# A change to a kernel

A Trainium2 kernel in raw Bass. Each change is traced through the code before it is run; then its result is given, and at the end why.

## The inputs

From the reference program:

~~~python
D_MODEL = 1024
BATCH = 1
SEQ = 512
DEPTH = 2
DEC_BATCH = 1
DEC_SEQ = 64
PAST_LEN = 512
CHUNK = 64
Q_BLOCK = 128
EPS = 1e-6
D_RNN = D_MODEL
LRU_BLOCKS = 16
LRU_BLOCK_W = D_RNN // LRU_BLOCKS
CONV_W = 4
LRU_C = 8.0
N_HEADS = 16
NOPE_DIM = 64
ROPE_DIM = 32
QK_DIM = NOPE_DIM + ROPE_DIM
V_DIM = D_MODEL // N_HEADS
Q_LORA = 384
KV_LORA = 256
ROPE_BASE = 10000.0
N_MEM = 256
MEM_HEADS = 4
MEM_HEAD_DIM = D_MODEL // MEM_HEADS
D_FF = 2816
N_EXPERTS = 8
TOP_K = 2
EXPERT_FF = 1024
N_DENSE = (DEPTH + 1) // 2
N_MOE = DEPTH // 2
SPLIT_POINTS = (D_RNN, 2 * D_RNN, 2 * D_RNN + Q_LORA, 2 * D_RNN + Q_LORA + KV_LORA,
                2 * D_RNN + Q_LORA + KV_LORA + ROPE_DIM, 2 * D_RNN + Q_LORA + KV_LORA + ROPE_DIM + D_MODEL)
IN_COLS = 2 * D_RNN + Q_LORA + KV_LORA + ROPE_DIM + 2 * D_MODEL
kernel_name = 'hybrid_rglru_mla_stream_step'
~~~

The reference program's inputs, by name, type and shape:

~~~text
x_prompt: float32 [1, 512, 1024]
x_sample: float32 [1, 64, 1024]
cache_ckv: float32 [2, 1, 512, 256]
cache_krope: float32 [2, 1, 512, 32]
cache_mem_k: float32 [2, 1, 256, 4, 256]
cache_mem_v: float32 [2, 1, 256, 4, 256]
state_lru: float32 [2, 1, 1024]
state_conv: float32 [2, 1, 3, 1024]
mem_prompt: float32 [1, 256, 1024]
norm_mix: float32 [2, 1024]
w_in: float32 [2, 1024, 4768]
conv_w: float32 [2, 4, 1024]
conv_b: float32 [2, 1024]
lru_wa: float32 [2, 16, 64, 64]
lru_ba: float32 [2, 1024]
lru_wi: float32 [2, 16, 64, 64]
lru_bi: float32 [2, 1024]
lru_lambda: float32 [2, 1024]
q_lat_norm: float32 [2, 384]
w_uq: float32 [2, 384, 1536]
kv_lat_norm: float32 [2, 256]
w_uk: float32 [2, 256, 1024]
w_uv: float32 [2, 256, 1024]
q_head_norm: float32 [2, 96]
k_head_norm: float32 [2, 96]
w_out: float32 [2, 1024, 1024]
norm_mem: float32 [2, 1024]
mem_in_norm: float32 [2, 1024]
w_mq: float32 [2, 1024, 1024]
w_mk: float32 [2, 1024, 1024]
w_mv: float32 [2, 1024, 1024]
w_mo: float32 [2, 1024, 1024]
mq_head_norm: float32 [2, 256]
mk_head_norm: float32 [2, 256]
norm_ffn: float32 [2, 1024]
ffn_w1: float32 [1, 1024, 2816]
ffn_w3: float32 [1, 1024, 2816]
ffn_w2: float32 [1, 2816, 1024]
moe_router: float32 [1, 1024, 8]
moe_router_b: float32 [1, 8]
moe_w1: float32 [1, 8, 1024, 1024]
moe_w3: float32 [1, 8, 1024, 1024]
moe_w2: float32 [1, 8, 1024, 1024]
~~~

## The kernel

This version passes the check below. Parts that the changes do not touch are left out, as marked.

~~~python
from contextlib import ExitStack
import concourse.bass as bass
from concourse import mybir
F32 = mybir.dt.float32
F32R = mybir.dt.float32r
I32 = mybir.dt.int32
U32 = mybir.dt.uint32
ALU = mybir.AluOpType
ACT = mybir.ActivationFunctionType
AX_X = mybir.AxisListType.X
P = 128
D = 1024
C = D // P
# ... lines 14 to 26 left out
BLOCKS = 16
RING = 6
SPLITS = 3
LATE = BLOCKS - 2
# ... lines 31 to 67 left out
    def n(self):
        return self.at()
    def slot(self, ring):
        assert self.i is None or self.per % ring == 0, (self.per, ring)
        return (self.k - 1) % ring
    def use(self, ring, each):
        v = ((self.k - 1) // ring + 1) * each
        return v if self.i is None else self.i * (self.per // ring * each) + v
PER = {
    ('mix', 'pe'): dict(unit=4, acc=8, xc_lo=1, tp=8),
    ('att', 'pe'): dict(q_lo=4, acc=18, v_lo=2, tp=40, p01=4, q_sq=4, p23=4, ka=2, unit=2),
    ('out', 'pe'): dict(unit=2, acc=4),
    ('mem', 'pe'): dict(unit=6, acc=16, mk=2, mc_in=2, tp=12, mq_sq=4, mq_lo=2, pm=2, pms=2),
    ('dense', 'pe'): dict(unit=12, acc=24, hidden=4),
    ('mix', 'act'): dict(acc=8, unit=4, xc=1, g_z=1, tp=8, g_gelu=1, lru_w=1),
    ('att', 'act'): dict(acc=18, s_max=8, tp=40, unit=2, mix_sum=2, v_lo=2),
    ('out', 'act'): dict(acc=4, unit=2),
    ('mem', 'act'): dict(unit=6, acc=16, mc_in=2, tp=12, s_max=4, mem_place=2),
    ('dense', 'act'): dict(acc=24, unit=12, f_hid=4),
    ('mix', 'dve'): dict(acc=8, dve_step=14, unit=4, bd_hi=1, xc_hi=1, g_sq=1, g_th=1, gatt=1, tp=8, lru_t=2, lru_a=2, lru_sqrt=1, grec=1),
    ('att', 'dve'): dict(acc=18, dve_step=84, p_exp=8, tp=40, k_sum=2, q_sq=4, q_hi=4, tp_hi=28, unit=2, mix_hi=2),
    ('out', 'dve'): dict(acc=4, unit=2, x_hi=4, x_sq=4, sq_sum=4),
    ('mem', 'dve'): dict(unit=6, acc=16, mem_place=2, mk_sq=4, dve_step=48, vm_hi=4, mq_hi=4, tp=12, tp_hi=10, p_exp=4, acc_hi=4),
    ('dense', 'dve'): dict(acc=24, unit=12, f_th=4, dve_step=4, f_hi=4, hidden=4),
}
def expert_units():
    up = lambda b: [(b, w, pair) for pair in range(4) for w in ("moe_w1", "moe_w3")]
    down = lambda b: [(b, "moe_w2", pair) for pair in range(4)]
# ... lines 96 to 104 stand in the diff
    return sum(raw_place(k) == raw_place(n) for k in range(n)) + 1
def raw_before(n):
    return max((k for k in range(n) if raw_place(k) == raw_place(n)), default=None)
# ... lines 108 to 114 stand in the diff
    return ap.rearrange("p (c n) -> p c n", n=UW)
def stream_step_kernel(nc, ins, outs):
    ctx = ExitStack()
    with ctx:
        top = [(nc.sbuf_base + 31) // 32 * 32]
        def at(name, shape, dt, offset):
            return nc.alloc_sbuf_tensor_at(name, shape, dt, offset=offset)
        def nbytes(shape):
            n = 4
            for k in shape[1:]:
                n *= k
            return (n + 31) // 32 * 32
        def fixed(name, shape, dt=F32):
            t = at(name, shape, dt, top[0])
            top[0] += nbytes(shape)
            return t
        X = fixed("X", [P, C, T])
        RAW0 = top[0]
        RAW = fixed("RAW", [P, 2, UNIT])
        WH = fixed("WH", [P, 2, UNIT], F32R)
        WL = fixed("WL", [P, 2, UNIT], F32R)
        VF = lambda kt, n, r=P: RAW[0:r, kt // 6, UA + kt % 6 * P:UA + (kt % 6 + n) * P]
        PT = fixed("PT", [P, C, DEPTH * ROWS])
        ident = fixed("ident", [P, P])
        ones = fixed("ones", [P, P])
        MK = fixed("MK", [1, 2 * P], F32R)
        SQ = fixed("SQ", [P, T])
        SQT = fixed("SQT", [P, T])
# ... lines 143 to 147 left out
        LAM = fixed("LAM", [P, C, 8])
# ... lines 149 to 161 left out
            def put(name, shape, dt=F32):
                t = at(name, shape, dt, o[0])
                o[0] += nbytes(shape)
                assert o[0] <= end, (name, o[0], end)
                ends[name] = o[0]
                return t
            return put
        put = region(A0, B0)
        XH, XL = put("XH", [P, C, T], F32R), put("XL", [P, C, T], F32R)
        put = region(B0, W0)
        YH, YL = put("YH", [P, C, T], F32R), put("YL", [P, C, T], F32R)
        put = region(B0, W0)
        REC, TGA = put("REC", [P, C, T]), put("TGA", [P, C, T])
        put = region(B0, W0)
        TOK = put("TOK", [P, TT, D])
        put = region(W0)
        PST = put("PST", [DEPTH * ROWS, D])
        put = region(W0)
# ... lines 180 to 190 left out
        put = region(W0)
# ... lines 192 to 198 left out
        put = region(A0, B0)
# ... lines 200 to 202 left out
        put = region(rest)
# ... lines 204 to 209 left out
        put = region(A0, B0)
# ... lines 211 to 216 left out
        put = region(W0)
        MTH, MTL = put("MTH", [P, C, N_MEM], F32R), put("MTL", [P, C, N_MEM], F32R)
        GMK = put("GMK", [P, MEM_D])
        QF = put("QF", [P, 2, T])
        PM = at("PM", [P, 4, N_MEM], F32, ends["GMK"])
        VMH, VML = put("VMH", [P, 2, 2, MEM_D], F32R), put("VML", [P, 2, 2, MEM_D], F32R)
        KMH, KML = put("KMH", [P, 2, 2, N_MEM], F32R), put("KML", [P, 2, 2, N_MEM], F32R)
        QMH, QML = put("QMH", [P, 2, T], F32R), put("QML", [P, 2, T], F32R)
        MEM = at("MEM", [P, 2, D], F32, ends["QML"])
        MC = at("MC", [P, 2, 2, MEM_D], F32, ends["QML"])
        MF = at("MF", [P, 2, MEM_D], F32, ends["QML"] + nbytes([P, 4, MEM_D]))
        MV = at("MV", [P, 2, MEM_D], F32, ends["QML"] + nbytes([P, 6, MEM_D]))
        PMH, PML = put("PMH", [P, 2, T], F32R), put("PML", [P, 2, T], F32R)
        put = region(W0)
        H1 = put("H1", [P, 2, T])
        TH = put("TH", [P, 2, T])
        GR = put("GR", [P, T])
        SO = [put("SO0", [8, D])]
        put = region(A0, B0)
        XG = put("XG", [P, C, T])
        put = region(A0, B0)
        WH3, WL3 = put("WH3", [P, UNIT], F32R), put("WL3", [P, UNIT], F32R)
        SELT = [put("SELT0", [P, T], F32R)]
        put = region(W0)
        XN_AT = W0
        XN = put("XN", [P, TT, D])
        LT = put("LT", [P, P])
        XB_AT = ends["LT"]
        XB = put("XB", [P, 2, D])
# ... lines 246 to 253 stand in the diff
        RB = put("RB", [P, EXPERTS])
        IOT = put("IOT", [P, P])
        LG = put("LG", [P, 6, TT, EXPERTS])
        LI = put("LI", [P, TT, EXPERTS], U32)
        MR = put("MR", [P, TT + 1, EXPERTS])
        RANK = put("RANK", [P, TT + 1, EXPERTS])
        FAR = put("FAR", [P, TT, EXPERTS])
        CM = put("CM", [P, EXPERTS, EXPERTS])
        NB = put("NB", [P, 4, EXPERTS])
        EB = put("EB", [P, EXPERTS])
        EBI = put("EBI", [P, EXPERTS], I32)
        PS = put("PS", [P, TOP_K, TT])
        PSI = put("PSI", [P, TOP_K, TT], I32)
        PSB = put("PSB", [P, 2, TOP_K, TT])
        GA = put("GA", [P, 4, TT])
        GB = put("GB", [P, 2, TT])
        GM = put("GM", [P, 2, TOP_K, TT])
        put = region(B0 + nbytes([P, TT, D]), W0)
        XT_AT = B0 + nbytes([P, TT, D])
        XTH, XTL = put("XTH", [P, C, P], F32R), put("XTL", [P, C, P], F32R)
        YB = put("YB", [P, 2, D])
        FINAL = [(at("YH0", [P, D], F32R, XB_AT), at("YL0", [P, D], F32R, XB_AT + 4 * D)),
                 (at("YH1", [P, D], F32R, XT_AT), at("YL1", [P, D], F32R, XT_AT + 4 * D))]
        SPLIT = [(WH[:, 0], WL[:, 0]), (WH[:, 1], WL[:, 1]), (WH3[:], WL3[:])]
        XL_AT = B0 - 2 * 4 * UNIT
        RING_AT = [XL_AT, XL_AT + 4 * UNIT, RAW0, RAW0 + 4 * UNIT, XN_AT, XN_AT + 4 * UNIT]
        MW = [at("MW%d" % k, [P, 2, D], F32, offset) for k, offset in enumerate(RING_AT)]
        XS = nc.dram_tensor("dispatched", [BLOCKS * P, D], F32)
        YS = nc.dram_tensor("returned", [BLOCKS * P, D], F32)
        ACC = ctx.enter_context(nc.psum_tensor("ACC", [P, 2, 2, 512], F32))
        TP = ctx.enter_context(nc.psum_tensor("TP", [P, 4, 512], F32))
# ... lines 285 to 303 left out
        def _(pe):
# ... lines 305 to 313 left out
            def open_tp():
                m = t.next("tp")
                pe.wait_ge(s["tp_free"], m.n)
                return TP[:, m.slot(4)]
# ... lines 318 to 364 left out
            for layer in range(DEPTH):
# ... lines 366 to 379 left out
                for n in (UW, UW, LAT - 2 * UW):
                    wh, wl = (unit3(w) for w in weights())
                    for pair in ((0, 1), (2, 3), (4,)):
                        bank = open_acc()
                        for h, tt in enumerate(pair):
# ... lines 385 to 416 left out
                def keys_and_values(wkv):
                    for tiles in ((0, 1, 2, 3), (5, 6, 7, 8), (4,)):
                        bank = open_acc()
                        for k, kt in enumerate(tiles):
# ... lines 421 to 454 left out
                def turn_probabilities(blocks):
                    bank = open_tp()
                    for k, src in enumerate(blocks):
# ... lines 458 to 473 left out
                def attend(head, w, first=False, last=False):
                    following = not (last and head == 1)
# ... lines 476 to 492 left out
                    if following:
# ... lines 494 to 496 left out
                    if following:
# ... lines 498 to 511 left out
                    if head == 1 and following:
# ... lines 513 to 520 left out
                for i in t.loop(3, **PER["att", "pe"]):
                    for pair in range(2):
# ... lines 523 to 533 left out
                for pair in range(4):
                    bank = open_tp()
                    for c in range(2):
                        for mt in range(2):
                            mm = nc.tensor.transpose(bank[:, (c * 2 + mt) * P:(c * 2 + mt + 1) * P],
                                                     MEM[:, mt, (pair * 2 + c) * P:(pair * 2 + c + 1) * P], ident[:, :])
                    mm.then_inc(s["tp_ready"], 1)
                pe.wait_ge(s["tp_free"], t.last("tp", 4))
                for i in t.loop(2, **PER["mem", "pe"]):
                    for head in range(2):
# ... lines 544 to 592 left out
                        for mt, turn in enumerate((nc.tensor.matmul, nc.tensor.transpose)):
# ... lines 594 to 596 left out
                        for dc in range(2):
                            bank = open_acc()
                            for which, (b, cols, n) in enumerate(((0, slice(0, SEQ), SEQ), (1, slice(SEQ, T), NEW))):
# ... lines 600 to 610 left out
                def ffn_piece(tiles):
                    for pair in range(tiles // 2):
# ... lines 613 to 627 left out
                else:
# ... lines 629 to 649 left out
                        mm.then_inc(s["acc_ready"], 1)
                    bank = open_tp()
                    pe.wait_ge(s["chosen"], 1)
                    marks = MR[:].rearrange("p t e -> p (t e)")
                    nc.tensor.matmul(bank[:, 0:(TT + 1) * EXPERTS], LT[:, :], marks, start=True, stop=False)
                    for back in range(1, TT + 1):
                        mm = nc.tensor.matmul(bank[:, back * EXPERTS:(TT + 1) * EXPERTS], ones[:, :], marks[:, 0:(TT + 1 - back) * EXPERTS],
                                              start=False, stop=back == TT)
                    mm.then_inc(s["tp_ready"], 1)
                    pe.wait_ge(s["acc_free"], t.last("acc", 2))
                    pe.wait_ge(s["outc"], layer + 1)
                    bank = open_acc()
                    for c in range(C):
                        mm = nc.tensor.transpose(bank[0:8, c // 4, (c % 4) * P:(c % 4 + 1) * P], OUTC[:, c, :], ident[:, :])
                    mm.then_inc(s["acc_ready"], 1)
                    for tt in range(TT):
                        bank = open_acc()
                        for c in range(C):
                            mm = nc.tensor.transpose(bank[0:rows(tt), c // 4, (c % 4) * P:(c % 4 + 1) * P],
                                                     X[:, c, tt * P:tt * P + rows(tt)], ident[:, :])
                        mm.then_inc(s["acc_ready"], 1)
                    pe.wait_ge(s["acc_free"], t.last("acc", 2))
                    pe.wait_ge(s["tp_free"], t.last("tp", 4))
                    for j in range(2):
                        pe.wait_ge(s["sel"], j + 1)
                        bank = open_acc()
                        for tt in range(TT):
                            n = rows(tt)
# ... lines 678 to 691 stand in the diff
                        wh, wl = (w.rearrange("p (j h n) -> p j h n", j=2, h=2) for w in SPLIT[n % SPLITS])
                        for j in range(2):
                            for h in range(2):
                                c = 2 * pair + j
                                mm = product(out[:, h, :], (lhs[0][:, c, :], lhs[1][:, c, :]), (wh[:, j, h, :], wl[:, j, h, :]),
                                             c == 0, c == last)
                        mm.then_inc(s["m_used"], 1)
                    def expert_up(b):
                        pe.wait_ge(s["m_xt"], b + 1)
                        if b:
                            pe.wait_ge(s["m_gated"], b)
                        for key in ups(b):
# ... lines 704 to 713 stand in the diff
                            pe.wait_ge(s["m_y"], b)
                        down_piece(b, range(4))
                    def turn_block(src):
                        for c in range(C):
                            mm = nc.tensor.transpose(TP[:, c // 4, (c % 4) * P:(c % 4 + 1) * P], src[:, c * P:(c + 1) * P], ident[:, :])
                        return mm
                    def turn_input(b):
                        pe.wait_ge(s["xb%d" % (b % 2)], 16 * (b // 2 + 1))
                        if b >= 2:
                            pe.wait_ge(s["m_gt"], b - 1)
                        turn_block(XB[:, b % 2, :]).then_inc(s["m_xb"], 1)
                    def turn_hidden(b):
                        pe.wait_ge(s["m_gated"], b + 1)
                        pe.wait_ge(s["m_xt"], min(b + 2, BLOCKS))
                        turn_block(HG).then_inc(s["m_gb"], 1)
                    def back_to_tokens(j):
                        high, low = FINAL[j]
                        for tt in range(TT):
                            n = j * TT + tt
                            if n >= 2:
                                pe.wait_ge(s["c_free"], n - 1)
                            for h in range(2):
                                out, mine = ACC[0:rows(tt), n % 2, h, :], SELT[j][:, tt * P:tt * P + rows(tt)]
                                nc.tensor.matmul(out, mine, high[:, h * 512:(h + 1) * 512], start=True, stop=False)
                                mm = nc.tensor.matmul(out, mine, low[:, h * 512:(h + 1) * 512], start=False, stop=True)
                            mm.then_inc(s["c_done"], 1)
                    turn_input(0)
                    for b in range(BLOCKS):
                        expert_up(b)
                        if b + 1 < BLOCKS:
# ... lines 744 to 747 left out
                    pe.wait_ge(s["m_gt"], BLOCKS)
                    pe.wait_ge(s["m_y"], BLOCKS - 1)
                    down_piece(BLOCKS - 1, (0, 1))
                    back_to_tokens(0)
                    down_piece(BLOCKS - 1, (2, 3))
                    pe.wait_ge(s["m_y"], BLOCKS)
                    back_to_tokens(1)
        @block.scalar
        def _(act):
            t = Tally(act)
            fn = nc.scalar.activation
            def split_high(n=UNIT):
# ... lines 760 to 762 left out
                fn(WH[:, k, 0:n], RAW[:, k, 0:n], ACT.Copy).then_inc(s["w_hi"], 1)
# ... lines 764 to 770 left out
            def prepare(m, c, row, to=XH):
                emptied(m)
                fn(row_of(to, c), row_of(X, c), ACT.Copy, scale=gain_of(c, row)).then_inc(s["x_hi"], 1)
                fn(SQT[:], row_of(X, c), ACT.Square).then_inc(s["x_sq"], 1)
            def turned(parts):
                m = t.next("tp")
                act.wait_ge(s["tp_ready"], m.n)
                todo = parts(TP[:, m.slot(4)])
                for k, (out, src, *gain) in enumerate(todo):
                    ins_ = fn(out, src, ACT.Copy, **({"scale": gain[0]} if gain else {}))
                    if k == len(todo) - 1:
                        ins_.then_inc(s["tp_hi"], 1)
            def turned_acc(parts):
# ... lines 784 to 786 left out
                for k, (out, src, *gain) in enumerate(todo):
                    ins_ = fn(out, src, ACT.Copy, **({"scale": gain[0]} if gain else {}))
                    if k == len(todo) - 1:
                        ins_.then_inc(s["acc_hi"], 1)
            def output_projection(row, to=XH):
                for i in t.loop(2, **PER["out", "act"]):
                    for u in range(2):
                        for f, m in enumerate(unit_tiles()):
# ... lines 795 to 803 left out
            for layer in range(DEPTH):
# ... lines 805 to 811 left out
                for i in t.loop(C // 2, **PER["mix", "act"]):
                    unit_tiles()
                    fn(BDH[:], BD[:, :, bass.ds(i * 2, 2), :], ACT.Copy).then_inc(s["bd_hi"], 1)
                    act.wait_ge(s["xc"], t.next("xc").n)
                    fn(XCH[:], XC[:], ACT.Copy).then_inc(s["xc_hi"], 1)
# ... lines 817 to 821 left out
                    pair = TGA[:, bass.ds(i * 2, 2), :]
                    fn(pair, pair, ACT.Tanh, scale=0.5).then_inc(s["gatt"], 1)
                    for f in range(2):
                        for gate, dst in enumerate((TR, TI)):
                            for h in range(2):
                                m = t.next("tp")
                                act.wait_ge(s["tp_ready"], m.n)
                                fn(dst[:, f, h * (CONV // 2):(h + 1) * (CONV // 2)], TP[:, m.slot(4), 0:CONV // 2], ACT.Tanh,
# ... lines 830 to 832 left out
                    for f in range(2):
                        sp, neg = (LAM[:, bass.ds(i * 2 + f, 1), j] for j in (0, 3))
                        fn(LU[:, f, :], TR[:, f, :], ACT.Tanh, bias=sp, scale=sp).then_inc(s["lru_t"], 1)
# ... lines 836 to 853 left out
                def values_high(first):
                    if not first:
                        act.wait_ge(s["tp_ready"], t.last("tp"))
                    fn(key_tiles(VH, 0, 6), VF(0, 6), ACT.Copy)
                    fn(key_tiles(VH, 6, 3), VF(6, 3), ACT.Copy).then_inc(s["v_hi"], 1)
                def keys_out(first=False):
                    if not first:
                        act.wait_ge(s["v_lo"], t.next("v_lo").n)
                    for n, kt in enumerate((0, 5, 4)):
# ... lines 863 to 867 left out
                        if kt == 4:
                            fn(VF(4, 1, NEW), bank[0:NEW, 0, P:2 * P], ACT.Copy)
                            fn(key_tiles(KF, 4, 1, NEW), bank[0:NEW, 0, 0:P], ACT.Copy).then_inc(s["acc_free"], 1)
                        else:
                            kv = bank.rearrange("p h (t n) -> p (h t) n", n=UW)
                            if kt == 0:
                                fn(VF(0, 4).rearrange("p (t n) -> p t n", n=P), kv[:, :, P:UW], ACT.Copy)
                            else:
                                fn(VF(5, 1), kv[:, 0, P:UW], ACT.Copy)
                                fn(VF(6, 3).rearrange("p (t n) -> p t n", n=P), kv[:, 1:4, P:UW], ACT.Copy)
                            fn(KF[:, kt:kt + 4].rearrange("p t a b -> p t (a b)"), kv[:, :, 0:P], ACT.Copy).then_inc(s["acc_free"], 1)
                    act.wait_ge(s["acc_free"], m.at(2))
                    fn(KA[:, :, :, 0:NOPE], KF[:], ACT.Square).then_inc(s["k_sq"], 1)
                def queries_high():
# ... lines 882 to 886 left out
                    fn(QTH[:], SQ[:], ACT.Copy).then_inc(s["q_hi"], 1)
# ... lines 888 to 900 left out
                def mixed_high(tile):
                    act.wait_ge(s["mix_sum"], t.next("mix_sum").n)
                    fn(YH[:, bass.ds(tile, 1), :], AO[:].rearrange("p (a b) -> p a b", a=1), ACT.Copy, scale=0.25)\
                        .then_inc(s["mix_hi"], 1)
                def attend(head, tile=None, first=False, last=False, split=UA):
                    following = not (last and head == 1)
# ... lines 907 to 913 left out
                    if following:
# ... lines 915 to 919 left out
                    if following:
# ... lines 921 to 929 left out
                    if head == 1 and following:
# ... lines 931 to 941 left out
                for i in t.loop(3, **PER["att", "act"]):
                    for pair in range(2):
                        attend(1)
                        attend(0, tile=i * 2 + pair)
# ... lines 946 to 962 left out
                for i in t.loop(2, **PER["mem", "act"]):
                    for head in range(2):
# ... lines 965 to 975 left out
                        fn(VMH[:, 0], MV[:], ACT.Copy).then_inc(s["vm_hi"], 1)
                        act.wait_ge(s["mc_in"], t.next("mc_in").at(0, 32))
                        fn(VMH[:, 1], MC[:, :, 1, :], ACT.Copy).then_inc(s["vm_hi"], 1)
                        for dc in range(2):
                            emptied(t.next("acc"))
                            fn((SQ, SQT)[dc][:], QF[:, dc, :], ACT.Square).then_inc(s["mq_sq"], 1)
                            fn(QMH[:, dc, :], QF[:, dc, :], ACT.Copy, scale=PT[:, dc, base + R_MQ:base + R_MQ + 1])\
# ... lines 983 to 1004 left out
                def hidden_tiles(tiles):
                    for pair in range(tiles // 2):
# ... lines 1007 to 1009 left out
                        act.wait_ge(s["f_hid"], t.next("f_hid").n)
                        fn(YH[:, 2 * pair:2 * pair + 2, :], H1[:], ACT.Copy).then_inc(s["f_hi"], 1)
                if layer == 0:
                    for i in t.loop(2, **PER["dense", "act"]):
                        hidden_tiles(8)
                        for k in range(4):
                            unit_tiles()
                    hidden_tiles(6)
                    for k in range(4):
                        for f, m in enumerate(unit_tiles()):
                            prepare(m, 2 * k + f, ROWS + R_MIX)
                    t.skip("acc", 1)
                else:
                    t.skip("tp", 3)
                    act.wait_ge(s["rt"], 1)
                    for tt in range(TT):
                        m = t.next("acc")
                        act.wait_ge(s["acc_ready"], m.n)
                        r = rows(tt)
                        fn(XN[0:r, tt, :].rearrange("p (a n) -> p a n", a=2), ACC[0:r, m.slot(2)], ACT.Copy, scale=rt[0:r, tt:tt + 1])\
                            .then_inc(s["acc_free"], 1)
                        act.wait_ge(s["acc_free"], m.at(2))
                        act.sem_inc(s["xn"], 1)
                    act.wait_ge(s["lg_diff"], 1)
                    fn(GA[:, 2, :], GA[:, 2, :], ACT.Exp).then_inc(s["lg_exp"], 1)
                    pairs = lambda two_banks: two_banks.rearrange("p a n -> p (a n)")
                    def halve(keys):
                        for key in keys:
# ... lines 1038 to 1044 stand in the diff
                        fn(XTH[:].rearrange("p c n -> p (c n)"), pairs(TP[:, 0:2]), ACT.Copy).then_inc(s["m_xh"], 1)
                    def gate_tanh(b):
                        act.wait_ge(s["m_used"], PLACE[b, "moe_w3", 3] + 1)
                        if b:
                            act.wait_ge(s["m_gated"], b)
                        fn(HT[:], pairs(ACC[:, 0]), ACT.Tanh, scale=0.5).then_inc(s["m_th"], 1)
                    def hidden_turned(b):
# ... lines 1052 to 1059 stand in the diff
                            fn(FINAL[b - LATE][0][:], pairs(TP[:, 2:4]), ACT.Copy).then_inc(s["m_yh"], 1)
                        else:
                            if b >= 2:
                                act.wait_ge(s["ys%d" % (b % 2)], 16 * (b // 2))
                            fn(YB[:, b % 2, :], pairs(TP[:, 2:4]), ACT.Copy).then_inc(s["m_y"], 1)
                    act.wait_ge(s["acc_free"], t.last("acc", 2))
                    halve(ups(0)[0:3])
                    t.skip("acc", 1 + TT)
                    for j in range(2):
                        m = t.next("acc")
                        act.wait_ge(s["acc_ready"], m.n)
                        fn(SELT[j][:], pairs(ACC[:, m.slot(2)])[:, 0:T], ACT.Copy).then_inc(s["acc_free"], 1)
                        act.wait_ge(s["acc_free"], m.at(2))
                    input_turned(0)
                    for b in range(BLOCKS):
# ... lines 1075 to 1087 stand in the diff
            t = Tally(dve)
            v = nc.vector
            def step(ins_):
                ins_.then_inc(s["dve_step"], 1)
                dve.wait_ge(s["dve_step"], t.next("dve_step").n)
            def split_low(n=UNIT):
                m = t.next("unit")
                k = m.slot(2)
                dve.wait_ge(s["w_hi"], m.n)
                v.tensor_tensor(WL[:, k, 0:n], RAW[:, k, 0:n], WH[:, k, 0:n].bitcast(F32), ALU.subtract).then_inc(s["w_lo"], 1)
            def take_acc():
                m = t.next("acc")
                dve.wait_ge(s["acc_ready"], m.n)
                return ACC[:, m.slot(2)], m
            def take_tp():
                m = t.next("tp")
                dve.wait_ge(s["tp_ready"], m.n)
                return TP[:, m.slot(4)], m
            def turned(parts):
                bank, m = take_tp()
                dve.wait_ge(s["tp_hi"], t.next("tp_hi").n)
                lows(parts(bank)).then_inc(s["tp_free"], 1)
            def turned_acc(parts):
                bank, m = take_acc()
                dve.wait_ge(s["acc_hi"], t.next("acc_hi").n)
                lows(parts(bank)).then_inc(s["acc_free"], 1)
            def lows(todo):
                for out, src, high, *gain in todo:
# ... lines 1116 to 1195 left out
            for layer in range(DEPTH):
# ... lines 1197 to 1224 left out
                for i in t.loop(C // 2, **PER["mix", "dve"]):
                    pair = bass.ds(i * 2, 2)
# ... lines 1227 to 1235 left out
                    v.tensor_copy(HBT[:], HB[:, pair, :])
                    dve.wait_ge(s["bd_hi"], t.next("bd_hi").n)
                    v.tensor_tensor(BDL[:], BD[:, :, pair, :], BDH[:].bitcast(F32), ALU.subtract)
                    dve.wait_ge(s["acc_free"], m.at(2))
                    v.tensor_copy(OUTC[:, pair, 0:3], XP[:, :, SEQ:SEQ + 3])
                    v.tensor_copy(OUTC[:, pair, 4:7], XP[:, :, T + 3:T + 6])
# ... lines 1242 to 1294 left out
                    v.tensor_copy(OUTC[:, pair, 3:4], TI[:, :, SEQ - 1:SEQ])
                    v.tensor_copy(OUTC[:, pair, 7:8], TI[:, :, T + 2:T + 3])
# ... lines 1297 to 1299 left out
                    step(v.scalar_tensor_tensor(out=REC[:, pair, :], in0=XP[:, :, 3:3 + T], scalar=1.0, in1=G[:], op0=ALU.add, op1=ALU.mult))
                v.memset(RPT[NEW:P, 4], 0.0)
                w_region_free()
                for n, width in enumerate((UW, UW, LAT - 2 * UW)):
                    for k, pair in enumerate(((0, 1), (2, 3), (4,))):
                        bank, m = take_acc()
                        for h, tt in enumerate(pair):
# ... lines 1307 to 1401 left out
                def attend(head, tile=None, first=False, last=False, split=UA):
                    following = not (last and head == 1)
# ... lines 1404 to 1425 left out
                    if head == 1 and following:
# ... lines 1427 to 1434 left out
                    if following:
# ... lines 1436 to 1440 left out
                    if following:
# ... lines 1442 to 1450 left out
                    if following:
                        query_scales()
                    if head == 1 and following:
# ... lines 1454 to 1464 left out
                for i in t.loop(3, **PER["att", "dve"]):
                    for pair in range(2):
                        attend(1)
                        attend(0, tile=i * 2 + pair)
# ... lines 1469 to 1554 left out
                def hidden_tiles(tiles):
                    for pair in range(tiles // 2):
# ... lines 1557 to 1571 left out
                        v.tensor_tensor(YL[:, 2 * pair:2 * pair + 2, :], H1[:], YH[:, 2 * pair:2 * pair + 2, :].bitcast(F32), ALU.subtract)\
# ... lines 1573 to 1594 left out
                else:
# ... lines 1596 to 1676 left out
                        if j:
                            dve.wait_ge(s["acc_ready"], t.last("acc"))
                        for tt in range(TT):
                            ins_ = v.tensor_scalar(SEL[:, tt, :], IOT[:], PSB[:, j, 0, tt:tt + 1], None, ALU.is_equal)
                        step(ins_)
                        for tt in range(TT):
                            ins_ = v.scalar_tensor_tensor(out=SEL[:, tt, :], in0=IOT[:], scalar=PSB[:, j, 1, tt:tt + 1], in1=SEL[:, tt, :],
                                                          op0=ALU.is_equal, op1=ALU.add)
                        ins_.then_inc(s["sel"], 1)
                        t.skip("acc", 1)
                    pairs = lambda two_banks: two_banks.rearrange("p a n -> p (a n)")
                    def halve_low(keys):
                        for key in keys:
                            k = TURN[key]
                            dve.wait_ge(s["m_hi"], k + 1)
                            high, low = SPLIT[k % SPLITS]
                            v.tensor_tensor(low, MW[raw_place(PLACE[key])][:].rearrange("p j n -> p (j n)"), high.bitcast(F32), ALU.subtract)\
                                .then_inc(s["m_lo"], 1)
                    def input_low(b):
                        dve.wait_ge(s["m_xh"], b + 1)
                        v.tensor_tensor(XTL[:].rearrange("p c n -> p (c n)"), pairs(TP[:, 0:2]),
                                        XTH[:].rearrange("p c n -> p (c n)").bitcast(F32), ALU.subtract).then_inc(s["m_xt"], 1)
                    def gated(b):
                        dve.wait_ge(s["m_th"], b + 1)
                        step(v.scalar_tensor_tensor(out=HT[:], in0=HT[:], scalar=1.0, in1=pairs(ACC[:, 0]), op0=ALU.add, op1=ALU.mult))
                        if b:
                            dve.wait_ge(s["m_gb"], b)
                        v.scalar_tensor_tensor(out=HG[:], in0=HT[:], scalar=0.5, in1=pairs(ACC[:, 1]), op0=ALU.mult, op1=ALU.mult)\
# ... lines 1705 to 1711 stand in the diff
                        dve.wait_ge(s["m_yh"], j + 1)
                        v.tensor_tensor(low[:], pairs(TP[:, 2:4]), high[:].bitcast(F32), ALU.subtract).then_inc(s["m_y"], 1)
                    def add_late(j):
                        for tt in range(TT):
                            n, r = j * TT + tt, rows(tt)
                            dve.wait_ge(s["c_done"], n + 1)
                            v.scalar_tensor_tensor(out=TOK[0:r, tt, :], in0=pairs(ACC[:, n % 2])[0:r], scalar=GB[0:r, j, tt:tt + 1],
                                                   in1=TOK[0:r, tt, :], op0=ALU.mult, op1=ALU.add).then_inc(s["c_free"], 1)
                    halve_low(ups(0)[0:3])
                    input_low(0)
                    for b in range(BLOCKS):
# ... lines 1723 to 1736 stand in the diff
                        for tt in range(TT):
                            r = rows(tt)
                            dve.wait_ge(s["yg%d" % tt], 16 * (k + 1))
                            v.scalar_tensor_tensor(out=TOK[0:r, tt, :], in0=XN[0:r, tt, :], scalar=GA[0:r, k, tt:tt + 1],
                                                   in1=TOK[0:r, tt, :], op0=ALU.mult, op1=ALU.add).then_inc(s["yg_used"], 1)
                    out_low(1)
                    dve.wait_ge(s["yg_used"], TOP_K * TT)
                    add_late(1)
        @block.gpsimd
        def _(pool):
            t = Tally(pool)
            load = pool.dma_start
            for name, n in (("acc_free", 2), ("tp_free", 4), ("w_lo", 2), ("mem_place", 1)):
                pool.sem_inc(s[name], n)
            nc.gpsimd.memset(ident[:], 0.0).then_inc(s["consts"], 1)
            nc.gpsimd.memset(PST[:], 0.0).then_inc(s["pst"], 1)
            nc.gpsimd.memset(MK[:, P:P + NEW].bitcast(F32), 0.0)
            nc.gpsimd.memset(ones[:], 1.0).then_inc(s["consts"], 1)
            pool.wait_ge(s["consts"], 2)
            nc.gpsimd.affine_select(out=ident[:], in_=ident[:], compare_op=ALU.not_equal, fill=1.0, base=0, pattern=[[-1, P]],
                                    channel_multiplier=1).then_inc(s["consts"], 1)
            nc.gpsimd.memset(MK[:, 0:NEW].bitcast(F32), 1.0)
            nc.gpsimd.memset(MK[:, NEW:P].bitcast(F32), 0.0)
            nc.gpsimd.memset(MK[:, P + NEW:2 * P].bitcast(F32), MASKED).then_inc(s["consts"], 1)
            pool.wait_ge(s["pst"], 1)
            n = 0
            for layer in range(DEPTH):
                r = layer * ROWS
# ... lines 1765 to 1783 left out
            for layer in range(DEPTH):
# ... lines 1785 to 1789 left out
                for gate, name in enumerate(("lru_wa", "lru_wi")):
# ... lines 1791 to 1793 left out
                if layer == 0:
                    nc.gpsimd.memset(ZT[:], 0.0).then_inc(s["zeros"], 1)
                    pool.wait_ge(s["zeros"], 1)
                    for k in range(BLOCKS // 4):
                        load(XS[k * 4 * P:(k + 1) * 4 * P, :].rearrange("(p t) (a n) -> p (t a) n", p=P, n=256),
                             ZT[:, :].unsqueeze(1).to_broadcast([P, 16, 256])).then_inc(s["cleared"], 16)
                    load(YS[LATE * P:BLOCKS * P, :].rearrange("(p t) (a n) -> p (t a) n", p=P, n=256),
                         ZT[:, :].unsqueeze(1).to_broadcast([P, 8, 256])).then_inc(s["cleared"], 16)
                    pool.wait_ge(s["cleared"], 16 * (BLOCKS // 4 + 1))
# ... lines 1803 to 1890 left out
            for b in range(BLOCKS):
                if b + 2 < BLOCKS:
# ... lines 1893 to 1897 left out
            pool.wait_ge(s["m_lo"], TURN[LATE, "moe_w2", 1] + 1)
# ... lines 1899 to 1909 left out
        def _(sp):
            t = Tally(sp)
            def unit(*pieces):
                m = t.next("unit")
                k = m.slot(2)
                sp.wait_ge(s["w_lo"], m.n)
                for dst, src in pieces:
                    sp.dma_start(dst(RAW[:, k]), src).then_inc(s["landed%d" % k], LANDED // len(pieces))
# ... lines 1918 to 1923 left out
            for layer in range(DEPTH):
# ... lines 1925 to 1928 left out
                for k, n in enumerate((UW, UW, LAT - 2 * UW)):
                    columns(w_in, 2 * D + k * UW, n)
                for i in t.loop(4, unit=2):
                    for group in range(2):
# ... lines 1933 to 1937 left out
                        sp.wait_ge(s["w_lo"], m.n)
                        heads = [bass.ds(i * 4 + group * 2 + h, 1) for h in range(2)]
                        for h in range(2):
                            sp.dma_start(q(RAW[:, k])[:, :, h:h + 1, 0:QK], uq[:, :, heads[h], :]).then_inc(s["landed%d" % k], 16)
                        for h in range(2):
                            sp.dma_start(q(RAW[:, k])[:, :, h:h + 1, QK:P], uq[:, :, heads[h], NOPE:QK]).then_inc(s["landed%d" % k], 16)
                        for j, name in enumerate(("w_uk", "w_uv")):
                            sp.dma_start(kv(RAW[:, k])[:, :, j * P:(j + 1) * P],
                                         rows_of(ins[name][layer])[:, :, bass.ds(i * 256 + group * P, P)]).then_inc(s["landed%d" % k], 16)
                sp.wait_ge(s["v_lo"], 8 * (layer + 1))
# ... lines 1948 to 1953 left out
                            columns(ins[name][layer], i * 512 + head * UW)
                for i in t.loop(2, unit=2):
                    for u in range(2):
                        columns(ins["w_mo"][layer], i * 512 + u * UW)
                def ffn(w1, w3, w2, at0, tiles):
                    for pair in range(tiles // 2):
                        columns(w1, at0 + pair * UW)
                        columns(w3, at0 + pair * UW)
                    for k in range(4):
                        columns(w2, k * UW, tiles=tiles)
                if layer == 0:
                    w1, w3, w2 = (ins[n][0] for n in ("ffn_w1", "ffn_w3", "ffn_w2"))
                    for i in t.loop(2, unit=12):
                        ffn(w1, w3, w2[bass.ds(i * 1024, 1024), :], i * 1024, 8)
                    ffn(w1, w3, w2[2048:D_FF, :], 2048, 6)
            m = t.next("unit")
            sp.wait_ge(s["w_lo"], m.n)
            sp.sem_inc(s["landed%d" % m.slot(2)], LANDED)
            expert = {b: b for b in range(EXPERTS)}
            for n, (b, w, pair) in enumerate(UNITS):
                if n == 0:
                    sp.wait_ge(s["x_low_free"], DEPTH)
                if n == 2:
                    sp.wait_ge(s["w_lo"], m.at(2))
                if n == 4:
                    sp.wait_ge(s["disp"], 16 * TOP_K * TT)
                    sp.wait_ge(s["eb"], 1)
                if b not in expert:
# ... lines 1982 to 1991 stand in the diff
                sp.wait_ge(s["c_free"], TT + tt + 1)
                dst = outs["y_prompt"][0, tt * P:(tt + 1) * P, :] if tt < 4 else outs["y_sample"][0]
                sp.dma_start(dst, TOK[0:rows(tt), tt, :]).then_inc(s["y_out"], 16)
            sp.wait_ge(s["y_out"], 16 * TT)
_INS = ['x_prompt', 'x_sample', 'cache_ckv', 'cache_krope', 'cache_mem_k', 'cache_mem_v', 'state_lru', 'state_conv',
        'mem_prompt', 'norm_mix', 'w_in', 'conv_w', 'conv_b', 'lru_wa', 'lru_ba', 'lru_wi', 'lru_bi', 'lru_lambda',
        'q_lat_norm', 'w_uq', 'kv_lat_norm', 'w_uk', 'w_uv', 'q_head_norm', 'k_head_norm', 'w_out',
        'norm_mem', 'mem_in_norm', 'w_mq', 'w_mk', 'w_mv', 'w_mo', 'mq_head_norm', 'mk_head_norm',
        'norm_ffn', 'ffn_w1', 'ffn_w3', 'ffn_w2', 'moe_router', 'moe_router_b', 'moe_w1', 'moe_w3', 'moe_w2']
_OUTS = [('y_prompt', (1, 512, 1024)), ('y_sample', (1, 64, 1024)), ('new_ckv_p', (2, 1, 512, 256)),
         ('new_krope_p', (2, 1, 512, 32)), ('new_lru_p', (2, 1, 1024)), ('new_conv_p', (2, 1, 3, 1024)),
         ('new_mem_k_p', (2, 1, 256, 4, 256)), ('new_mem_v_p', (2, 1, 256, 4, 256)),
         ('new_ckv_s', (2, 1, 64, 256)), ('new_krope_s', (2, 1, 64, 32)), ('new_lru_s', (2, 1, 1024)),
         ('new_conv_s', (2, 1, 3, 1024))]
def rope_tables():
    import numpy as _np
    half = 16
    inv_freq = (_np.float32(10000.0) ** (-_np.arange(half, dtype=_np.float32) / _np.float32(half))).astype(_np.float32)
    ang = _np.arange(576, dtype=_np.float32)[None, :] * inv_freq[:, None]
    cos, sin = _np.cos(ang), _np.sin(ang)
    tok = _np.stack([_np.concatenate([cos, cos]), _np.concatenate([-sin, sin])]).transpose(2, 0, 1)
    rows = _np.concatenate([_np.ones((64, 576)), cos, cos, sin, -sin])
    return _np.ascontiguousarray(tok, _np.float32), _np.ascontiguousarray(rows, _np.float32)
def kernel(**inputs):
    import numpy as _np
    import concourse.bacc as _bacc
    from concourse import mybir as _mybir
    from concourse.bass_utils import run_bass_kernel_spmd as _run
# ... lines 2020 to 2033 left out
~~~

## The check

Each version is built for the chip and then run in the instruction-level simulator with its race detector on. The run must end, and the outputs must be finite and agree with the reference within bounds. A version can fail by a data race, a semaphore race, a deadlock, NaN or inf, wrong values, a read of memory that it has not written, or a refusal by the build. The simulator fills memory that was never written with NaN and refuses most reads of bytes that still belong to an earlier tile.

## Change 1, to the kernel above

~~~diff
--- before.py
+++ after.py
@@ -96,9 +96,7 @@
     return up(0) + [u for b in range(1, BLOCKS) for u in up(b) + down(b - 1)] + down(BLOCKS - 1)
 UNITS = expert_units()
 PLACE = {u: n for n, u in enumerate(UNITS)}
-WHOLE = ("moe_w2", 3)
-HALVED = [u for u in UNITS if u[1:] != WHOLE]
-TURN = {u: n for n, u in enumerate(HALVED)}
+TURN = PLACE
 def raw_place(n):
     return n % RING if n < len(UNITS) - RING else n % RING % 4
 def raw_turn(n):
@@ -108,7 +106,7 @@
 def ups(b):
     return [(b, w, pair) for pair in range(4) for w in ("moe_w1", "moe_w3")]
 def downs(b):
-    return [(b, "moe_w2", pair) for pair in range(3)]
+    return [(b, "moe_w2", pair) for pair in range(4)]
 def following(b):
     return ups(b + 1)[0:3] if b + 1 < BLOCKS else downs(b)
 def unit3(ap):
@@ -246,8 +244,7 @@
         HT_AT = ends["XB"]
         HT, HG = put("HT", [P, D]), put("HG", [P, D])
         SEL = at("SEL", [P, TT, P], F32, HT_AT)
-        GTH, GTL = put("GTH", [P, 6, P], F32R), put("GTL", [P, 6, P], F32R)
-        GT = put("GT", [P, 2, P])
+        GTH, GTL = put("GTH", [P, C, P], F32R), put("GTL", [P, C, P], F32R)
         SO.append(put("SO1", [8, D]))
         SELT.append(put("SELT1", [P, T], F32R))
         RW = put("RW", [P, C, EXPERTS])
@@ -678,14 +675,6 @@
                             mm = nc.tensor.transpose(bank[:, tt // 4, (tt % 4) * P:(tt % 4) * P + n], SEL[0:n, tt, :], ident[0:n, 0:n])
                         mm.then_inc(s["acc_ready"], 1)
                     pe.wait_ge(s["acc_free"], t.last("acc", 2))
-                    def whole_unit(key, out, lhs):
-                        n = PLACE[key]
-                        pe.wait_ge(s["mw%d" % raw_place(n)], 16 * raw_turn(n))
-                        for j in range(2):
-                            for h in range(2):
-                                mm = nc.tensor.matmul(out[:, h, :], lhs[:, j, :], MW[raw_place(n)][:, j, h * 512:(h + 1) * 512],
-                                                      start=False, stop=j == 1)
-                        mm.then_inc(s["m_used"], 1)
                     def halved_unit(key, out, lhs, last):
                         n, pair = TURN[key], key[2]
                         pe.wait_ge(s["m_lo"], n + 1)
@@ -704,10 +693,7 @@
                             halved_unit(key, ACC[:, int(key[1] == "moe_w3")], (XTH, XTL), C - 1)
                     def down_piece(b, pairs):
                         for pair in pairs:
-                            if pair == 3:
-                                whole_unit((b, "moe_w2", 3), TP[:, 2:4], GT)
-                            else:
-                                halved_unit((b, "moe_w2", pair), TP[:, 2:4], (GTH, GTL), None)
+                            halved_unit((b, "moe_w2", pair), TP[:, 2:4], (GTH, GTL), C - 1)
                     def expert_down(b):
                         pe.wait_ge(s["m_gt"], b + 1)
                         if b:
@@ -1038,7 +1024,7 @@
                             n, k = PLACE[key], TURN[key]
                             act.wait_ge(s["mw%d" % raw_place(n)], 16 * raw_turn(n))
                             if k >= SPLITS:
-                                act.wait_ge(s["m_used"], PLACE[HALVED[k - SPLITS]] + 1)
+                                act.wait_ge(s["m_used"], k - SPLITS + 1)
                             fn(SPLIT[k % SPLITS][0], MW[raw_place(n)][:].rearrange("p j n -> p (j n)"), ACT.Copy).then_inc(s["m_hi"], 1)
                     def input_turned(b):
                         act.wait_ge(s["m_xb"], b + 1)
@@ -1052,8 +1038,7 @@
                         act.wait_ge(s["m_gb"], b + 1)
                         if b:
                             act.wait_ge(s["m_used"], PLACE[b - 1, "moe_w2", 3] + 1)
-                        fn(GT[:].rearrange("p c n -> p (c n)"), TP[:, 1, 2 * P:4 * P], ACT.Copy)
-                        fn(GTH[:].rearrange("p c n -> p (c n)"), pairs(TP[:, 0:2])[:, 0:6 * P], ACT.Copy).then_inc(s["m_gh"], 1)
+                        fn(GTH[:].rearrange("p c n -> p (c n)"), pairs(TP[:, 0:2]), ACT.Copy).then_inc(s["m_gh"], 1)
                     def block_out(b):
                         act.wait_ge(s["m_used"], PLACE[b, "moe_w2", 3] + 1)
                         if b >= LATE:
@@ -1075,13 +1060,14 @@
                         halve(ups(b)[3:8])
                         halve(downs(b - 1)[0:2] if b else following(b)[0:2])
                         gate_tanh(b)
-                        halve(downs(b - 1)[2:3] if b else following(b)[2:3])
+                        halve(downs(b - 1)[2:4] if b else following(b)[2:3])
                         if b + 1 < BLOCKS:
                             input_turned(b + 1)
                         if b:
-                            halve(following(b))
+                            halve(following(b)[0:3])
                             block_out(b - 1)
                         hidden_turned(b)
+                    halve(downs(BLOCKS - 1)[3:4])
                     block_out(BLOCKS - 1)
         @block.vector
         def _(dve):
@@ -1705,7 +1691,7 @@
                             .then_inc(s["m_gated"], 1)
                     def hidden_low(b):
                         dve.wait_ge(s["m_gh"], b + 1)
-                        v.tensor_tensor(GTL[:].rearrange("p c n -> p (c n)"), pairs(TP[:, 0:2])[:, 0:6 * P],
+                        v.tensor_tensor(GTL[:].rearrange("p c n -> p (c n)"), pairs(TP[:, 0:2]),
                                         GTH[:].rearrange("p c n -> p (c n)").bitcast(F32), ALU.subtract).then_inc(s["m_gt"], 1)
                     def out_low(j):
                         high, low = FINAL[j]
@@ -1723,14 +1709,15 @@
                         halve_low(ups(b)[3:8])
                         halve_low(downs(b - 1)[0:2] if b else following(b)[0:2])
                         gated(b)
-                        halve_low(downs(b - 1)[2:3] if b else following(b)[2:3])
+                        halve_low(downs(b - 1)[2:4] if b else following(b)[2:3])
                         if b + 1 < BLOCKS:
                             input_low(b + 1)
                         if b:
-                            halve_low(following(b))
+                            halve_low(following(b)[0:3])
                             if b - 1 >= LATE:
                                 out_low(b - 1 - LATE)
                         hidden_low(b)
+                    halve_low(downs(BLOCKS - 1)[3:4])
                     add_late(0)
                     dve.wait_ge(s["c_free"], TT)
                     for k in range(TOP_K):
@@ -1982,10 +1969,7 @@
                     expert[b] = sp.value_load(EBI[0:1, b - EXPERTS:b - EXPERTS + 1], min_val=0, max_val=EXPERTS - 1)
                 before = raw_before(n)
                 if before is not None:
-                    if UNITS[before] in TURN:
-                        sp.wait_ge(s["m_lo"], TURN[UNITS[before]] + 1)
-                    else:
-                        sp.wait_ge(s["m_used"], before + 1)
+                    sp.wait_ge(s["m_lo"], before + 1)
                 rows_ = ins[w][0, bass.ds(expert[b], 1)].rearrange("o (c p) n -> p (o c) n", p=P)
                 sp.dma_start(MW[raw_place(n)][:], rows_[:, 2 * pair:2 * pair + 2, :]).then_inc(s["mw%d" % raw_place(n)], 16)
             for tt in range(TT):
~~~

### Trace

1. Hunks in order.
- TURN becomes PLACE; WHOLE and HALVED go.
- `downs(b)` now yields 4 pairs.
- GTH and GTL grow from 6 to 8 tiles and GT goes; tensors put after them in W0 move.
- PE: `whole_unit` goes, and with it its wait on `mw`; `down_piece` uses `halved_unit` for all pairs with `C - 1`.
- ACT: the split-buffer wait becomes `k - SPLITS + 1`; one copy of TP banks 0 and 1 goes into GTH; the halving calls change and one is added after the loop.
- DVE: GTL takes all of TP[:, 0:2]; matching `halve_low` changes.
- SP: the reload wait is always `m_lo >= before + 1`.

2. Numbering. UNITS is up(0) at 0..7, then for b = 1..15 up(b) at 12b-4..12b+3 and down(b-1) at 12b+4..12b+7, and last down(15) at 188..191. ACT halves 0,1,2 first. At b=0: 3..7, then `following(0)[0:2]` 8,9, then 10. At b=1: 11..15, 16,17, then `downs(0)[2:4]` 18,19, then 20,21,22. At b=15: 179..183, 184,185, 186,187, then `following(15)[0:3]` 188,189,190, and after the loop 191. Every index comes once and in order, so the k-th `m_hi` belongs to unit k. DVE has the same list with `m_lo`. Both counters end at 192.

3. Does PE increment `m_used` in the same order? up(0), up(1), down(0), and so on gives one `mm.then_inc(s["m_used"], 1)` per unit in PLACE order. The placing of `expert_down(b - 1)` after `expert_up(b)` is in lines 744 to 747, left out and unchanged; `ups` and `down_piece` follow that order in the UNITS list, and the tail `down_piece(BLOCKS - 1, ...)` agrees. Unit k reuses SPLIT[k % 3], last held by k-3, and `m_used >= k - 3 + 1` says exactly that unit k-3 was consumed. The increment sits on the last matmul, and the Trainium skill (TensorE) states that matmuls complete in program order.

4. Are WH and WL safe? ACT writes the high part after that wait. DVE writes the low part after `m_hi >= k+1`, so it inherits the wait. PE waits `m_lo >= n+1`, covering both writes. For 191, buffer 2 was last held by 188; ACT waits `m_used >= 189`. This holds.

5. Raw ring. `raw_place` is n % 6 below 186; 186..191 go to 0,1,2,3,0,1. Unit 19 is in slot 1; unit 25 reloads it after `m_lo >= 20`. Formerly PE read slot 1 directly for pair 3; now only ACT and DVE read it, and `m_lo` 20 follows both reads. Unit 190 (slot 0) has before = 186 and waits 187; unit 191 (slot 1) has before = 187 and waits 188. ACT waits each `mw` at 16 * raw_turn, and the next load on that semaphore starts only after the former one was consumed, so no two loads share a semaphore in flight.

6. Can XN be overwritten early? Slots 4 and 5 lie at XN_AT. Their last units are 184 and 185. Pool waits `m_lo >= TURN[LATE, "moe_w2", 1] + 1`; this is PLACE[14, "moe_w2", 1] + 1 = 12*15+4+1+1 = 186. That is the value at which unit 185 has been read. It closes.

7. Deadlock, block 1. Halving 18 waits `m_used >= 16`, the end of up(1), whose units 8..15 were all halved earlier. Halving 19 waits `m_used >= 17`, so PE must finish unit 16 of down(0). PE needs `m_gt >= 1` (hidden_low(0), in the previous trip) and `m_lo >= 17` (DVE halves 16 before `gated(1)`). A preceding `turn_input(2)` on PE waits only on `xb0` and `m_gt >= 1`, neither of which needs ACT's `input_turned(2)`. Now ACT reaches `input_turned(2)`. Then 20, 21, 22 wait 18, 19, 20; PE's units 17, 18, 19 need `m_lo` 18, 19, 20, which DVE issues before `input_low(2)`. No cycle. `block_out(0)` waits 20, already met. PE's `turn_hidden(1)` waits `m_xt >= 3`, after `input_low(2)`, which precedes DVE's 20..22.

8. Would a middle trip differ? At b=7, down(6) is at 88..91. ACT halves 91 after `m_used >= 89`; PE's `expert_down(6)` needs `m_gt >= 7` and `m_y >= 6`, given by hidden_low(6) and block_out(5), both in trip 6. Units 92..94 wait 90..92. The pattern of step 7 repeats.

9. Last trip. ACT: 186, 187 wait `m_used` 184, 185; 188..190 wait 186..188, all inside down(14). block_out(14) waits 188 and writes YH0. hidden_turned(15) waits `m_gb >= 16`. PE's turn_hidden(15) needs `m_gated >= 16` and `m_xt >= 16`, both given. ACT then halves 191, waiting `m_used >= 189`: PE unit 188 needs `m_gt >= 16` (hidden_low(15)) and `m_y >= 15`, which is 14 from YB copies plus out_low(0) on DVE, ahead of hidden_low(15). So PE runs `down_piece(15, (0, 1))` and 191 becomes halvable.

10. Does the added `halve_low(downs(15)[3:4])` block `add_late(0)` in a circle? DVE waits `m_hi >= 192` before serving `c_free`. PE in `back_to_tokens(0)` may stall at n=2 on `c_free >= 1`, but units 188 and 189 were issued before that, so ACT's wait at 189 is met independently. DVE proceeds, PE resumes, `down_piece(15, (2, 3))` finds `m_lo` 191 and 192. block_out(15) waits `m_used >= 192`, and out_low(1) follows. No circle; SP's load of 191 needs only `m_lo >= 188`.

11. GTH and GTL. Old GTH covered columns 0..767 and GT the remaining two tiles. The new copy takes [P, 1024] from TP[:, 0:2] into [P, 8*128]: sizes match, and the same form is used for XTH. ACT waits for down(b-1)'s last unit before writing; DVE writes GTL after `m_gh >= b+1`. PE reads after `m_gt >= b+1`. `turn_input(b+2)` waits `m_gt >= b+1` before writing TP banks 0 and 1 again, so ACT and DVE reads have finished. The Trainium skill (PSUM) warns of collisions per bank and quadrant: meanwhile PE accumulates at most in the ACC banks, others than those read.

12. Accumulation. `halved_unit` takes c = 2*pair + j, 0..7; start at c == 0, stop at c == 7 = `C - 1`. GTH[:, 7, :] exists now. The banks TP[:, 2:4] each get one group per block, the first write with start. Values are x_hi + x_lo split products for pair 3 in place of an F32 product; up units use the same product, so accuracy is of their kind. `product` itself is unprinted.

13. Space. GTH + GTL were 6144 plus GT 1024 = 7168; now 8192, growth 1024 B per partition. W0 region: XN 20480, LT 512, XB 8192, HT and HG 8192, GTH and GTL 8192, SO1 4096, SELT1 2304 = 51968; the small ones RW..GM add 256+32+512+960+160+192+192+160+256+128+32+32+64+64+96+96+64+96 = 3392, total 55360. Is there room? The memory phase, also in `region(W0)` with its default end, puts MTH/MTL 16384, GMK 1024, QF 4608, VM 8192, KM 8192, QM 9216, PM halves 9216 = 56832 with MEM_D = 256. That passes the same assert, so 55360 fits. SEL at HT_AT needs 2560 within HT's 4096.

14. Moved tensors (SO1 to GM) shift by 1024 B over bytes of earlier phases. They overlapped MC, MF, MV, PMH and PML already. The waits before the first writes of RW, RB and IOT are in left-out lines, so a wait on only part of the region cannot be excluded. No printed line names a partial one. Names: no printed line still uses GT, HALVED, WHOLE or `whole_unit`.

15. Weighing. No certain fault was found. The riskiest new access is the split of unit 191 into WH3 and WL3 after the loop; it is closed by `act.wait_ge(s["m_used"], k - SPLITS + 1)` at 189, reachable because PE issues `down_piece(BLOCKS - 1, (0, 1))` before `back_to_tokens(0)`. The remaining doubt is the 1024-byte shift against unprinted waits. The forecast is that the version passes.

Verdict before the run: it passes the check (chance of passing: 90 in 100).

### Result

The version passed the check. It also gave the right result on a Trainium2 chip.

## Why change 1 passed

A near version deadlocked:

~~~text
DeadlockException: Deadlock detected!
simulate(): machine quiescent with 15 timeline(s) still parked — deadlock:
  Core 0: PE waits for DVE, DVE waits for ACT, ACT waits for PE.
  Core 0: PE is stuck at I-19529 (EventSemaphore, just before kernel.py:304): m_gt (Sem144) is 15 and must be >= 16. DVE I-29741 (TensorTensor, kernel.py:1693) would add 1, but comes 2 instructions after I-29737, where DVE is stuc
~~~

From that version to this one:

~~~diff
--- before.py
+++ after.py
@@ -1065,7 +1065,8 @@
                             input_turned(b + 1)
                         if b:
-                            halve(following(b))
+                            halve(following(b)[0:3])
                             block_out(b - 1)
                         hidden_turned(b)
+                    halve(downs(BLOCKS - 1)[3:4])
                     block_out(BLOCKS - 1)
         @block.vector
@@ -1713,8 +1714,9 @@
                             input_low(b + 1)
                         if b:
-                            halve_low(following(b))
+                            halve_low(following(b)[0:3])
                             if b - 1 >= LATE:
                                 out_low(b - 1 - LATE)
                         hidden_low(b)
+                    halve_low(downs(BLOCKS - 1)[3:4])
                     add_late(0)
                     dve.wait_ge(s["c_free"], TT)
~~~

The weak spot is the last unit, 191 = (15, "moe_w2", 3). It uses split buffer 191 % 3 = 2, last held by 188, so ACT must pass `act.wait_ge(s["m_used"], k - SPLITS + 1)` with 189. Unit 188 opens down(15), and PE issues it only after `m_gt` reaches 16, which comes from `hidden_low(15)`. So 191 cannot be halved before `hidden_turned(15)` and `hidden_low(15)`. `halve(following(b)[0:3])` stops at 190, whose wait is 188, met inside down(14). `halve(downs(BLOCKS - 1)[3:4])` after the loop takes 191.

The near version called `halve(following(b))`, and `following(15)` now has four entries. Its message shows PE holding at `m_gt` 15 of 16, DVE waiting for ACT and ACT for PE, with the DVE subtraction that would add the 1 queued behind DVE's blocked wait. That matches: ACT likely at `m_used` 189 and DVE at `m_hi` 192, waits the message does not name. The matching move on DVE is needed too, because DVE would still wait for `m_hi` 192 ahead of `hidden_low(15)`.

The deciding rule comes from the code and the message: a wait must not stand ahead, in its own queue, of work its incrementer needs.

The trace in hindsight. Steps 9 and 10 decided it: 191 waits for `m_used` 189, PE needs `m_gt` 16 first, and units 188 and 189 are issued before `back_to_tokens(0)`. Recounted: 192 units, waits 186 to 188 for units 188 to 190, 1024 bytes of growth, totals 55360 and 56832.

Steps 3 and 7 rested on the unprinted PE loop body for the place of `expert_down` and `turn_hidden`, step 12 on the unprinted `product`, and step 14 left open the waits for the shifted tensors. The simulator pass settles these for its run, and the chip result was right as well. The trace named no second fault.

To carry over. When a list of prefetched units grows by one on a ring of split buffers, compute the reuse wait of the last unit in the last trip, and check on every engine that halves it that nothing the consumer needs first is queued behind that wait.
